# A change to a kernel

A Trainium2 kernel in Tile for eight cores. Each change is traced through the code before it is run; then its result is given, and at the end why.

## The inputs

From the reference program:

~~~python
D_MODEL = 1024
BATCH = 1
SEQ = 1024
DEPTH = 2
MIX_WIDTH = D_MODEL
A_WIDTH = MIX_WIDTH // 2
B_WIDTH = MIX_WIDTH - A_WIDTH
A_HEADS = 8
A_HEAD_DIM = A_WIDTH // A_HEADS
B_HEADS = 8
CHUNK = 128
CONV_WIDTH = 3
IN_COLS = 2 * A_WIDTH + 3 * B_WIDTH
POOL_WINDOWS = (2, 4, 8, 16)
POOL_GROUPS = len(POOL_WINDOWS)
POOL_GROUP_DIM = D_MODEL // POOL_GROUPS
N_GROUPS = 4
EXPERTS_PER_GROUP = 8
N_EXPERTS = N_GROUPS * EXPERTS_PER_GROUP
TOP_K = 2
D_EXPERT = D_MODEL // 2
DISPATCH_BLOCK = 128
EPS = 1e-6
N_EVEN = (DEPTH + 1) // 2
N_ODD = DEPTH // 2
kernel_name = "hybrid_sgu_conv_pool_hmoe_adaln"
_drawn_inputs = setup_float32
def setup_float32(seed: int = 0) -> dict:
    key = jax.random.key(0)
    ks = jax.random.split(key, 24)
    D = D_MODEL
    def nrm(k, shape, scale):
        return jax.random.normal(k, shape, jnp.float32) * scale
    gate_offset = jnp.concatenate([jnp.zeros((2 * D,), jnp.float32), jnp.ones((D,), jnp.float32),
                                   jnp.zeros((2 * D,), jnp.float32), jnp.ones((D,), jnp.float32)])
    return {
        "x": nrm(ks[0], (BATCH, SEQ, D), 1.0),
        "c": nrm(ks[1], (BATCH, D), 1.0),
        "w_ada": nrm(ks[2], (DEPTH, D, 6 * D), 0.25 * D ** -0.5),
        "b_ada": nrm(ks[3], (DEPTH, 6 * D), 0.02) + gate_offset,
        "norm_mix_g": 1.0 + nrm(ks[4], (DEPTH, D), 0.02),
        "norm_ffn_g": 1.0 + nrm(ks[5], (DEPTH, D), 0.02),
        "w_in_even": nrm(ks[6], (N_EVEN, D, IN_COLS), D ** -0.5),
        "sgu_norm_g": 1.0 + nrm(ks[7], (N_EVEN, A_WIDTH), 0.02),
        "w_spatial": nrm(ks[8], (N_EVEN, A_HEADS, CHUNK, CHUNK), CHUNK ** -0.5),
        "b_spatial": 1.0 + nrm(ks[9], (N_EVEN, A_HEADS, CHUNK), 0.02),
        "conv_w": nrm(ks[10], (N_EVEN, CONV_WIDTH, B_WIDTH), CONV_WIDTH ** -0.5),
        "w_out_even": nrm(ks[11], (N_EVEN, MIX_WIDTH, D), MIX_WIDTH ** -0.5),
        "w_pool": nrm(ks[12], (N_ODD, POOL_GROUPS, POOL_GROUP_DIM, POOL_GROUP_DIM), POOL_GROUP_DIM ** -0.5),
        "pool_scale": 1.0 + nrm(ks[13], (N_ODD, D), 0.02),
        "w_group_router": nrm(ks[14], (DEPTH, D, N_GROUPS), D ** -0.5),
        "b_group_router": nrm(ks[15], (DEPTH, N_GROUPS), 0.01),
        "w_expert_router": nrm(ks[16], (DEPTH, D, N_EXPERTS), D ** -0.5),
        "b_expert_router": nrm(ks[17], (DEPTH, N_EXPERTS), 0.01),
        "moe_w_gate": nrm(ks[18], (DEPTH, N_EXPERTS, D, D_EXPERT), D ** -0.5),
        "moe_w_up": nrm(ks[19], (DEPTH, N_EXPERTS, D, D_EXPERT), D ** -0.5),
        "moe_w_down": nrm(ks[20], (DEPTH, N_EXPERTS, D_EXPERT, D), D_EXPERT ** -0.5),
        "final_norm_g": 1.0 + nrm(ks[21], (D,), 0.02),
    }
def setup_float32(seed=0):
    import zlib
    import numpy as np
    out = dict(_drawn_inputs(seed))
    spreads = {}
    factors = {'sgu_norm_g': 8.575,
     'pool_scale': 10.155,
     'b_group_router': 26.301,
     'b_expert_router': 11.318,
     'final_norm_g': 7.581,
     'norm_ffn_g': 3.132,
     'b_spatial': 4.304}
    for name, (base, spread) in spreads.items():
        noise = np.random.default_rng([zlib.crc32(name.encode()), seed]).standard_normal(out[name].shape)
        drawn = base * np.exp(spread * noise) if base else spread * noise
        out[name] = __import__('jax').numpy.asarray(drawn.astype(out[name].dtype))
    for name, factor in factors.items():
        out[name] = (out[name] * factor).astype(out[name].dtype)
    return out
def setup_inputs():
    return {k: jnp.asarray(v).astype(jnp.bfloat16) for k, v in setup_float32(0).items()}
~~~

## The kernel

This version passes the check below. Parts that the changes do not touch are left out, as marked.

~~~python
import numpy as np
import concourse.bass as bass
from concourse import mybir
from concourse import masks
from contextlib import ExitStack, nullcontext
BF = mybir.dt.bfloat16
F16 = mybir.dt.float16
F32 = mybir.dt.float32
U32 = mybir.dt.uint32
I32 = mybir.dt.int32
ALU = mybir.AluOpType
ACTF = mybir.ActivationFunctionType
AX = mybir.AxisListType
# ... lines 14 to 18 left out
W0 = 24
# ... lines 20 to 42 left out
def kernel(tc, ins, outs):
    nc = tc.nc
    V, A, P, T, SP = nc.vector, nc.scalar, nc.gpsimd, nc.tensor, nc.sync
# ... lines 46 to 52 left out
    with ExitStack() as es:
        cp = es.enter_context(tc.sbuf_pool(name="const", bufs=1))
        wp = es.enter_context(tc.sbuf_pool(name="wts", bufs=11))
        sp = es.enter_context(tc.sbuf_pool(name="work", bufs=1))
        rp = es.enter_context(tc.sbuf_pool(name="rot", bufs=2))
        dp = es.enter_context(tc.tile_pool(name="dram", bufs=1, space=bass.MemoryType.DRAM))
        pp = es.enter_context(tc.psum_pool(name="psum", bufs=6))
        pa_pool = es.enter_context(tc.psum_pool(name="psacc", bufs=1))
        def ps(shape, dt=F32):
            return pp.tile(shape, dt, name="ps", tag="ps")
        def after(inst, *earlier):
            for e_ in earlier:
                tc.add_manual_dep(inst.ins, e_.ins.name,
                                  mybir.DependencyInfo(mybir.DependencyClass.Sync, mybir.DependencyReason.DATA), reason="load order")
# ... lines 67 to 86 left out
        ident32 = cp.tile([128, 128], F32, name="ident32")
# ... lines 88 to 95 left out
        P.affine_select(out=tri[:], in_=onesb[:], pattern=[[1, 128]], compare_op=ALU.is_gt, fill=0.0, base=0, channel_multiplier=-1)
        caus = cp.tile([128, 128], BF, name="caus")
        P.affine_select(out=caus[:], in_=onesb[:], pattern=[[1, 128]], compare_op=ALU.is_ge, fill=0.0, base=0, channel_multiplier=-1)
# ... lines 99 to 113 left out
        epsc = cp.tile([128, 1], F32, name="epsc")
# ... lines 115 to 118 left out
        junk = cp.tile([128, 1], F32, name="junk")
        c2 = cp.tile([32, 128], BF, name="c2")
        P.dma_start(out=c2[16:28, :], in_=ins["conv_w"][0].rearrange("w (k p) -> (w k) p", p=128))
        P.dma_start(out=c2[28:32, :], in_=ins["sgu_norm_g"][0].rearrange("(k p) -> k p", p=128))
        P.dma_start(out=c2[0:8, :], in_=ins["pool_scale"][0].rearrange("(k p) -> k p", p=128))
        P.dma_start(out=c2[8:16, :], in_=ins["final_norm_g"][:].rearrange("(k p) -> k p", p=128))
        wsp = sp.tile([128, 8, 128], BF, name="wsp", tag="yr3")
        P.dma_start(out=wsp[:], in_=ins["w_spatial"][0].rearrange("h t s -> t h s"))
        ctab = cp.tile([128, 65], F32, name="ctab")
        P.dma_start(out=ctab[:], in_=table[bass.ds(pid, 1), :].rearrange("a f -> (a f)").partition_broadcast(128))
# ... lines 129 to 139 left out
        def modulation(l, w, *dep):
            p_ = ps([128, 6, 2])
            for j in range(6):
                for k in range(8):
                    mm = T.matmul(p_[:, j, :], w[j // 3][:, k, (j % 3) * 128:(j % 3 + 1) * 128], chl[:, k, :], start=k == 0, stop=k == 7)
                    after(mm, *dep)
            mine = sp.tile([128, 6], F32, name="modmine%d" % l)
            red = V.tensor_reduce(mine[:], p_[:], AX.X, ALU.add)
            return red, mine
        def exchange_mod(every, mine):
            with tc.collective(replica_groups=GROUPS, shared_outs=[every[:]], sems=1) as cc:
                (recv,) = cc.sems
                inc = cc.remote_dma_broadcast_einops(every[:], mine[:], remote_sem=recv, repeat="R p f -> S p R f")
                cc.wait_inc(recv, inc, acquire=[every[:]])
        def finish_mod(l, every):
# ... lines 155 to 160 left out
            return dict(last=last, Am=Am, Bm=mod[:, 0:8], gm=mod[:, 16:24], Af=Af, Bf=mod[:, 24:32], gf=mod[:, 40:48])
        e0 = sp.tile([128, 8, 6], F32, name="modall0")
        red0, mm0 = modulation(0, wa0)
# ... lines 164 to 166 left out
        xT = sp.tile([128, 8, 130], F32, name="xT", tag="xT")
        p1 = ps([128, 8, 128], BF)
        p2 = ps([128, 8, 2], BF)
# ... lines 170 to 173 left out
        A.copy(xT[:, :, 2:130], p1[:])
        x_there = V.tensor_copy(xT[:, :, 0:2], p2[:])
# ... lines 176 to 181 left out
        wa1 = [wchunk(ins["w_ada"][1, :, i * 384:(i + 1) * 384].rearrange("(k p) f -> p k f", p=128)) for i in range(2)]
        def small(out_, in_):
            after(P.dma_start(out=out_, in_=in_), red0)
        wr = [cp.tile([128, 8, 36], BF, name="wr%d" % l) for l in range(2)]
        br = [cp.tile([1, 36], BF, name="br%d" % l) for l in range(2)]
        def load_router(l, dep):
            for out_, in_ in ((wr[l][:, :, 0:32], ins["w_expert_router"][l].rearrange("(k p) e -> p k e", p=128)),
                              (wr[l][:, :, 32:36], ins["w_group_router"][l].rearrange("(k p) e -> p k e", p=128)),
                              (br[l][:, 0:32], ins["b_expert_router"][l:l + 1, :]), (br[l][:, 32:36], ins["b_group_router"][l:l + 1, :])):
                after(P.dma_start(out=out_, in_=in_), dep)
# ... lines 192 to 197 left out
        p_ = ps([128, 128], BF)
# ... lines 199 to 202 left out
        m0 = finish_mod(0, e0)
        def rstd_of(x, n):
            sq = sp.tile([128, 8, n], BF, name="sq", tag="sq")
            A.activation(sq[:, 0:6], x[:, 0:6], ACTF.Square)
            P.tensor_tensor(sq[:, 6:8], x[:, 6:8], x[:, 6:8], ALU.mult)
            pm = ps([128, n])
            for b in range(8):
                T.matmul(pm[:], onesk[:], sq[:, b, :], start=b == 0, stop=b == 7)
            rstd = sp.tile([128, n], F32, name="rstd", tag="rstd")
            A.activation(rstd[:], pm[:], ACTF.Sqrt, bias=epsc[:])
            V.reciprocal(rstd[:], rstd[:])
            return rstd
        def rstd_tok(sq, nb):
            pm = ps([128, 1])
            for b in range(8):
                T.matmul(pm[:], sq[:, b, :], onesk[:, 0:1], start=b == 0, stop=b == 7)
            r = sp.tile([128, 1], F32, name="rtok", tag="rtok")
# ... lines 220 to 245 stand in the diff
        def row_of(dgs, out_):
            for hf in range(2):
                pt = ps([128, 512])
                for n in range(2):
                    T.matmul(pt[:], onesb[:], dgs[n][:, 4 * hf:4 * hf + 4].rearrange("p a b -> p (a b)"), start=n == 0, stop=n == 1)
                A.copy(out_[:, 512 * hf:512 * hf + 512], pt[:])
        def router_consts(l, m, *dep):
            w32 = sp.tile([128, 8, 36], F32, name="w32", tag="w32")
            after(A.copy(w32[:], wr[l][:]), *dep)
            pw = ps([1, 36])
            T.matmul(pw[:], onesb[0:1, 0:1], br[l][:], start=True, stop=False)
            for k in range(8):
                T.matmul(pw[:], m["Bf"][:, k:k + 1], w32[:, k, :], start=False, stop=k == 7)
            wrow = sp.tile([1, 36], F32, name="wrow", tag="wrow")
            A.copy(wrow[:], pw[:])
            return w32, wrow
        def router_row(wrow):
            pw2 = ps([128, 36])
            T.matmul(pw2[:], ones32[:].to_broadcast([1, 128]), wrow[:], start=True, stop=True)
            wb = sp.tile([128, 36], F32, name="wb", tag="wb")
            A.copy(wb[:], pw2[:])
            return wb
# ... lines 268 to 275 stand in the diff
        xr0 = sp.tile([128, 8, 130], F32, name="xr0", tag="big0")
        hs = [sp.tile([128, 8, 130], BF, name="h%d" % i, tag="h%s" % ("hi", "lo")[i]) for i in range(2)]
        for hf in range(2):
            bs = slice(4 * hf, 4 * hf + 4)
            V.tensor_tensor(xr0[:, bs], xT[:, bs], rstd0[:].unsqueeze(1).to_broadcast([128, 4, 130]), ALU.mult)
        for hf in range(4):
            bs = slice(2 * hf, 2 * hf + 2)
            for b in range(2 * hf, 2 * hf + 2):
                A.activation(hs[0][:, b, :], xr0[:, b, :], ACTF.Identity, bias=m0["Bm"][:, b:b + 1], scale=m0["Am"][:, b:b + 1])
                V.tensor_scalar(xr0[:, b, :], xr0[:, b, :], m0["Am"][:, b:b + 1], m0["Bm"][:, b:b + 1], ALU.mult, ALU.add)
            V.tensor_tensor(hs[1][:, bs], xr0[:, bs], hs[0][:, bs], ALU.subtract)
        pv = ps([128, 8, 64])
        for k in range(8):
# ... lines 289 to 304 stand in the diff
            for g in range(4 // per):
                p_ = ps([128, per, n])
                for mm in range(per):
                    m = g * per + mm
                    for k in range(8):
                        for s in range(2):
                            T.matmul(p_[:, mm, :], w_in[cidx][:, k, m * 128:(m + 1) * 128], hs[s][:, k, lo:130],
                                     start=k == 0 and s == 0, stop=k == 7 and s == 1)
                tiles.append(p_)
# ... lines 314 to 316 left out
        p_ = ps([128, 32], BF)
# ... lines 318 to 320 left out
        p1 = ps([128, 8, 128], BF)
        for h in range(8):
            T.transpose(p1[:, h, :], wsp[:, h, :], identb[:])
        V.tensor_tensor(wT[:], p1[:], caus[:].unsqueeze(1).to_broadcast([128, 8, 128]), ALU.mult)
        pc = dmajor(3, 130, 0)
        z = sp.tile([128, 4, 130], F32, name="z", tag="xe")
        for g in range(2):
            A.copy(z[:, 2 * g:2 * g + 2, :], pc[g][:])
        px = dmajor(4, 130, 0)
        for g in range(2):
            V.tensor_tensor(z[:, 2 * g:2 * g + 2, :], z[:, 2 * g:2 * g + 2, :], px[g][:], ALU.mult)
        V.tensor_scalar(z[:, :, 0:2], z[:, :, 0:2], flag, None, ALU.mult)
        cv = sp.tile([128, 4, 128], F32, name="cv", tag="cvt")
        for b in range(4):
            V.tensor_scalar(cv[:, b, :], z[:, b, 0:128], col2[:, 16 + b:17 + b], None, ALU.mult)
# ... lines 336 to 343 stand in the diff
            T.matmul(o, vh[:, hd, :], wT[:, hd, :], start=True, stop=False)
            T.matmul(o, vl[:, hd, :], wT[:, hd, :], start=False, stop=True)
# ... lines 346 to 352 stand in the diff
        P.tensor_tensor(yl[:, 0:4], y32[:, 0:4], yh[:, 0:4], ALU.subtract)
        (pb,) = dmajor(2, 128, 2)
        ylast = V.tensor_tensor(y32[:, 4:8, :], cv[:], pb[:], ALU.mult)
        A.copy(yh[:, 4:8], y32[:, 4:8])
        V.tensor_tensor(yl[:, 4:8], y32[:, 4:8], yh[:, 4:8], ALU.subtract)
        after(V.tensor_copy(sel[:].rearrange("p a b -> p (a b)"), sel32[:]), ylast)
# ... lines 359 to 365 stand in the diff
            for kh in range(2):
                for hf in range(2):
                    if kh == 1 and hf == 0:
# ... lines 369 to 374 stand in the diff
                            for yy in (yh, yl):
                                T.matmul(pxm[hf][:, mm, :], w_out[hf][:, k, mm * 128:(mm + 1) * 128], yy[:, k, :],
                                         start=kh == 0 and mm == 0 and k == 0 and yy is yh, stop=kh == 1 and k == 7 and yy is yl, skip_group_check=True)
        for hf in range(2):
            for mm in range(4):
                m = hf * 4 + mm
                V.scalar_tensor_tensor(xm[:, m, :], pxm[hf][:, mm, :], m0["gm"][:, m:m + 1], xT[:, m, 2:130], ALU.mult, ALU.add)
# ... lines 382 to 384 left out
                    ins["moe_w_down"][l, e].rearrange("(k p) f -> p k f", p=128))
        def load_expert(l, e, i):
            return wchunk(expert_src(l, e)[i], *hold.get((l, 3 * e + i), ()))
        def load_stream(l, e, i):
            src = expert_src(l, e)[i]
# ... lines 390 to 396 stand in the diff
            Mw = M
            if not first:
                V.tensor_scalar(inw[:], pq[:], float(W), None, ALU.is_lt)
                Mw = sp.tile([128, 8, 4], BF, name="Mw", tag="Mw")
                V.tensor_tensor(Mw[:], M[:], inw[:], ALU.mult)
            ppos = ps([128, 8, 4])
            T.matmul(ppos[:], tri[:], Mw[:], start=True, stop=False)
            for j in range(7):
                T.matmul(ppos[:, j + 1:8, :], onesb[:], Mw[:, j:j + 1, :].to_broadcast([128, 7 - j, 4]), start=False, stop=j == 6)
            pm = sp.tile([128, 8, 4], F32, name="pm", tag="pm")
            V.scalar_tensor_tensor(pm[:], ppos[:], 1.0, Mw[:], ALU.add, ALU.mult)
            tks, xr, gs, SC, Ss = [], [], [], [], []
            def rows_of():
                if first:
                    V.tensor_scalar(inw[:], pq[:], float(W), None, ALU.is_lt)
                rc = sp.tile([128, 8, 4], F32, name="rc", tag="rc")
                V.tensor_scalar(rc[:], pq[:], 12.0, 84.0, ALU.is_ge, ALU.mult)
                V.tensor_tensor(rc[:], rc[:], pq[:], ALU.add)
                V.scalar_tensor_tensor(rc[:], inw[:], -1000.0, rc[:], ALU.mult, ALU.add)
                V.scalar_tensor_tensor(tg[:, :, :, 3], rc[:], 1000.0, tile12[:], ALU.add, ALU.add)
            def gates_of(e):
                ptk = ps([128, 3])
# ... lines 419 to 422 left out
                g_ = sp.tile([128, 1], F32, name="gs", tag="gs%d" % e)
                V.tensor_scalar(g_[:], tk[:, 0:1], tk[:, 1:2], 1.0 / HID_SCALE, ALU.add, ALU.mult)
                sc = sp.tile([128, 192], F16, name="sc", tag="sc%d" % e)
                V.tensor_scalar(sc[:], iota_r[:], tk[:, 2:3], None, ALU.is_equal)
                gs.append(g_)
                SC.append(sc)
            for e in range(4):
                S = rp.tile([128, 8, 128], F16, name="S", tag="S")
                Ss.append(S)
                for j in range(8):
                    (P if j >= 6 and e == 0 else V).tensor_scalar(S[:, j, :], iota_s[:], pm[:, j, e:e + 1], None, ALU.is_equal)
                pix = ps([128, 1])
                for j in range(8):
                    T.matmul(pix[:], S[:, j, :], tg[:, j, e, 0:1], start=j == 0, stop=j == 7)
                ix = sp.tile([128, 1], U32, name="ix", tag="ix%d" % e)
                V.tensor_copy(ix[:], pix[:])
                if e == 0:
                    ready()
                xr_ = rp.tile([128, 1024], F16, name="xr", tag="xr%d" % (e % 2))
                P.indirect_dma_start(out=xr_[:], out_offset=None, in_=hd[:],
                                     in_offset=bass.IndirectOffsetOnAxis(ap=ix[:, 0:1], axis=0))
                xr.append(xr_)
                if e == 0:
                    if first:
                        late_masks()
                    rows_of()
                if l == 0 and first and e == 3:
# ... lines 450 to 453 left out
            U = sp.tile([96, 2, 4, 128], F16, name="U", tag="U")
            def rows_back():
                pqo = ps([128, 32])
                T.matmul(pqo[:], tri[:], Mo[:], start=True, stop=True)
                qo = sp.tile([128, 32], BF, name="qo", tag="qo")
                V.scalar_tensor_tensor(qo[:], pqo[:], 1.0, Mo[:], ALU.add, ALU.mult)
                pqt = ps([32, 128], BF)
# ... lines 461 to 464 left out
            def rows_back2(qt):
                pQ = ps([96, 4, 128])
                for e in range(4):
                    T.matmul(pQ[:, e, :], sel[:, e, :], qt[:], start=True, stop=True)
                for b in range(2):
                    V.tensor_scalar(U[:, b], pQ[:], cmpq[:, b:b + 1], None, ALU.is_equal)
                if W == 16:
                    V.tensor_scalar(qmask[:], pQ[:], 16.5, None, ALU.is_lt)
# ... lines 473 to 479 stand in the diff
                incs = []
                def transposes(e):
                    pt = ps([128, 8, 128], F16)
                    for k in range(8):
                        T.transpose(pt[:, k, :], xr[e][:, k * 128:(k + 1) * 128], ident16[:])
                    xg = rp.tile([128, 8, 128], F16, name="xg", tag="xg")
                    A.copy(xg[:, 0:4], pt[:, 0:4])
                    st[e]["got"] = got = V.tensor_copy(xg[:, 4:8], pt[:, 4:8])
                    if first and e == 0:
                        for i in range(6 if l == 0 else 9, 12):
                            hold[(l, i)] = (got,)
                    st[e]["xg"] = xg
                def proj(e, i):
                    w_ = weights(l, e, i)
                    p_ = ps([128, 4, 128])
                    xg = st[e]["xg"]
                    for f in range(4):
                        for k in range(8):
                            T.matmul(p_[:, f, :], w_[:, k, f * 128:(f + 1) * 128], xg[:, k, :], start=k == 0, stop=k == 7)
                    if i == 0:
                        sa = rp.tile([128, 4, 128], F32, name="sa", tag="sa")
                        silu = A.activation(sa[:], p_[:], ACTF.Silu)
                        if l == 0 and first and e == 2:
                            after(SP.dma_start(out=wpl[:], in_=ins["w_pool"][0].rearrange("g (k p) e -> p g k e", p=128)), st[e]["got"])
                        st[e]["sa"] = sa
                        if l == 0 and first and e == 3:
                            hold[(1, 0)] = (silu,)
                    else:
                        hid = rp.tile([128, 4, 128], F16, name="hid", tag="hid")
                        for hf in range(2):
                            V.scalar_tensor_tensor(hid[:, 2 * hf:2 * hf + 2], st[e]["sa"][:, 2 * hf:2 * hf + 2], HID_SCALE,
                                                   p_[:, 2 * hf:2 * hf + 2], ALU.mult, ALU.mult)
                        st[e]["hid"] = hid
                def down(e):
                    wd = weights(l, e, 2)
                    hid = st[e]["hid"]
                    y16 = rp.tile([128, 1024], F16, name="y16", tag="y16")
                    for hf in range(2):
# ... lines 518 to 527 stand in the diff
                    ys = rp.tile([96, 2, 1024], F16, name="ys", tag="ys")
                    for hf in range(2):
                        for b in range(2):
                            pc_ = ps([96, 512])
                            T.matmul(pc_[:], SC[e][:, b * 96:(b + 1) * 96], y16[:, hf * 512:(hf + 1) * 512], start=True, stop=True)
                            if b == 0:
                                A.copy(ys[:, b, hf * 512:(hf + 1) * 512], pc_[:])
                            else:
                                last = V.tensor_copy(ys[:, b, hf * 512:(hf + 1) * 512], pc_[:])
                    incs.append(cc.remote_dma_broadcast_einops(recv[e][:], ys[:], remote_sem=cc.sems[e],
                                                               rearrange="R (S a) b f -> S (R a) b f", sizes=dict(a=12)))
# ... lines 539 to 548 stand in the diff
                qt = rows_back()
                proj(0, 1)
                rows_back2(qt)
                for e in range(1, 4):
                    proj(e, 0)
                    down(e - 1)
# ... lines 555 to 558 left out
                    if e == 1 and first and l == 0:
                        second_layer_consts(3, st[2]["got"])
                    if e == 2 and first and l == 0:
                        second_layer_consts(1, st[3]["got"])
                down(3)
                if first:
                    unpack(0)
                last_ys = send(3)
                if between is not None:
                    between()
                    tc.mark_branch_hint_location("more%d" % l, engines=[PE])
                    if l == 0:
                        second_layer_consts(2)
# ... lines 572 to 589 stand in the diff
                    A.activation(xA[:, b, :], xm[:, b, :], ACTF.Copy, scale=m["Af"][:, b:b + 1])
                else:
                    (P if b in (1, 3) else V).tensor_scalar(xA[:, b, :], xm[:, b, :], m["Af"][:, b:b + 1], None, ALU.mult)
                if b % 2 == 1:
                    A.activation(sq[:, b - 1:b + 1], xm[:, b - 1:b + 1], ACTF.Square)
            mine = sp.tile([128, 1024], F16, name="mine", tag="mine")
            hd = dp.tile([1024, 1024], F16, name="hd%d" % l)
            ga = sp.tile([128, 8, 32], F32, name="ga", tag="ga")
            shared = [hd[:], ga[:]]
            cstack = ExitStack()
            if extra is not None:
                shared.append(extra[0][:])
            cc = cstack.enter_context(tc.collective(replica_groups=GROUPS, shared_outs=shared, sems=4))
            cstack.enter_context(tc.manual_schedule(engines={POOL}))
            xts = [ps([128, 4, 128]) for _ in range(2)]
            pr = ps([128, 36])
            for b in range(8):
                T.transpose(xts[b // 4][:, b % 4, :], xA[:, b, :], ident32[:])
                T.matmul(pr[:], xA[:, b, :], w32[:, b, :], start=b == 0, stop=b == 7)
                if b == 5:
                    rt = rstd_tok(sq, 8)
            A.activation(junk[:], rt[:], ACTF.Exp, scale=0.0)
            for hf in range(2):
                V.scalar_tensor_tensor(mine[:, 512 * hf:512 * hf + 512], xts[hf][:].rearrange("p a b -> p (a b)"), rt[:],
                                       bbc[:, 512 * hf:512 * hf + 512], ALU.mult, ALU.add)
            ih0 = cc.remote_dma_broadcast_einops(hd[:, 0:512], mine[:, 0:512], remote_sem=cc.sems[0], repeat="R p f -> S (R p) f")
            logits = V.scalar_tensor_tensor(lg[:, 0:36], pr[:], rt[:], wb[:], ALU.mult, ALU.add)
# ... lines 617 to 624 left out
            A.activation(eg[:], lg[:, 32:36], ACTF.Exp, bias=ngm[:])
# ... lines 626 to 630 left out
            V.tensor_tensor(em[:], lg[:, 0:32].rearrange("p (g e) -> p g e", g=4), pen[:].unsqueeze(2).to_broadcast([128, 4, 8]), ALU.add)
# ... lines 632 to 639 left out
            A.activation(ed[:], e8[:, 1:2], ACTF.Exp, bias=ngm2[:])
            V.max_index(j8[:], e8[:], emf)
            V.tensor_copy(jf[:], j8[:, 0:2])
            V.tensor_reduce(gsum[:], eg[:], AX.X, ALU.add)
            den = sp.tile([128, 1], F32, name="den", tag="den")
            V.scalar_tensor_tensor(den[:], ed[:], 1.0, gsum[:], ALU.add, ALU.mult)
            g1 = sp.tile([128, 1], F32, name="g1", tag="g1")
            g2 = sp.tile([128, 1], F32, name="g2", tag="g2")
            V.reciprocal(g1[:], den[:])
# ... lines 649 to 653 left out
            gates = V.tensor_tensor(gd[:], gd[:], gd2[:], ALU.add)
            A.activation(junk[:], ed[:], ACTF.Silu, scale=0.0)
            if l == 0:
                for i in range(5, 6):
                    hold[(l, i)] = (gates,)
            if extra is not None:
                e1_, mm1_ = extra[0], extra[1](logits)
                ie = cc.remote_dma_broadcast_einops(e1_[:], mm1_[:], remote_sem=cc.sems[3], repeat="R p f -> S p R f")
            ig = cc.remote_dma_broadcast_einops(ga[:], gd[:], remote_sem=cc.sems[1], repeat="R p f -> S p R f")
            ih1 = cc.remote_dma_broadcast_einops(hd[:, 512:1024], mine[:, 512:1024], remote_sem=cc.sems[2], repeat="R p f -> S (R p) f")
            cc.wait_inc(cc.sems[1], ig, acquire=[ga[:]])
            def ready():
                cc.wait_inc(cc.sems[0], ih0, acquire=[hd[:, 0:512]])
                cc.wait_inc(cc.sems[2], ih1, acquire=[hd[:, 512:1024]])
                if extra is not None:
                    cc.wait_inc(cc.sems[3], ie, acquire=[e1_[:]])
                cstack.close()
            M = sp.tile([128, 8, 4], BF, name="M", tag="M")
            V.tensor_scalar(M[:], ga[:, :, bass.ds(pid * 4, 4)], 0.0, None, ALU.is_gt)
            Mo = sp.tile([128, 32], BF, name="Mo", tag="Mo")
            def late_masks():
                gmy = sp.tile([128, 8, 4], F32, name="gmy", tag="gmy")
                V.tensor_copy(gmy[:], ga[:, :, bass.ds(pid * 4, 4)])
# ... lines 677 to 683 stand in the diff
            box = []
            def check_counts():
                V.tensor_scalar(Mall[:], ga[:], 0.0, None, ALU.is_gt)
                pcn = ps([128, 8, 32])
                T.matmul(pcn[:], onesb[:], Mall[:], start=True, stop=True)
                V.tensor_reduce(cn[:, 0:1], pcn[:].rearrange("p a b -> p (a b)"), AX.X, ALU.max)
                ce = sp.tile([128, 32], F32, name="ce", tag="ce")
                V.tensor_reduce(ce[:], pcn[:].rearrange("p j e -> p e j"), AX.X, ALU.add)
                V.tensor_reduce(cn[:, 1:2], ce[:], AX.X, ALU.max)
                V.tensor_scalar(cn[:, 0:1], cn[:, 0:1], W0 + 0.5, None, ALU.is_gt)
                V.scalar_tensor_tensor(cn[:, 2:3], cn[:, 1:2], 128.5, cn[:, 0:1], ALU.is_gt, ALU.add)
# ... lines 695 to 701 stand in the diff
                T.matmul(pq[:], tri[:], Mall[:], start=True, stop=True)
                pf = ps([128, 8, 32])
# ... lines 704 to 710 stand in the diff
                V.tensor_tensor(left[:], left[:], lq[:], ALU.max)
                V.tensor_tensor(Mall[:], left[:], Mall[:], ALU.mult)
                V.tensor_copy(M[:], Mall[:, :, bass.ds(pid * 4, 4)])
                V.tensor_copy(Mo[:], Mall[:, bass.ds(pid, 1), :].rearrange("p a e -> p (a e)"))
                pcn2 = ps([128, 8, 32])
                T.matmul(pcn2[:], onesb[:], Mall[:], start=True, stop=True)
                V.tensor_reduce(cn[:, 0:1], pcn2[:].rearrange("p a b -> p (a b)"), AX.X, ALU.max)
                V.tensor_scalar(lq[:, 0, 0:8], iota_e[:, 0:8], 16.0, cn[:, 0:1], ALU.mult, ALU.is_lt)
                V.tensor_reduce(cn[:, 1:2], lq[:, 0, 0:8], AX.X, ALU.add)
# ... lines 720 to 736 stand in the diff
        def second_layer_consts(part, *dep):
            if part == 0:
                m1.update(finish_mod(1, e1))
# ... lines 740 to 749 stand in the diff
            band = cp.tile([128, 4, 128], BF, name="band")
            bandh = cp.tile([128, 4, 16], BF, name="bandh")
            dg = sp.tile([128, 4, 16], F32, name="dg")
            after(V.reciprocal(dg[:], ctab[:, 0:64].rearrange("p (g t) -> p g t", g=4)), *dep)
            Aw = cp.tile([128, 8], F32, name="Aw")
            act52 = cp.tile([128, 52], F32, name="act52")
            gps = cp.tile([128, 8], F32, name="gps")
            after(V.tensor_tensor(gps[:], m1["gm"], col2[:, 0:8], ALU.mult), *dep)
            for g, w in enumerate((2, 4, 8, 16)):
                after(P.affine_select(out=band[:, g, :], in_=caus[:], pattern=[[-1, 128]], compare_op=ALU.is_ge, fill=0.0, base=w - 1, channel_multiplier=1), *dep)
                after(P.affine_select(out=bandh[:, g, :], in_=onesb[:, 0:16], pattern=[[-1, 16]], compare_op=ALU.is_ge, fill=0.0, base=w - 129, channel_multiplier=1), *dep)
                after(P.tensor_scalar(Aw[:, 2 * g:2 * g + 2], m1["Am"][:, 2 * g:2 * g + 2], 1.0 / w, None, ALU.mult), *dep)
                for i in range(2):
                    b, o = 2 * g + i, HO[g] + i * HW[g]
                    P.tensor_scalar(act52[:, o:o + HW[g]], onesb[:, 0:HW[g]], Aw[:, b:b + 1], flag, ALU.mult, ALU.mult)
            for g, w in enumerate((2, 4, 8, 16)):
                V.scalar_tensor_tensor(band[:, g, 16:128], identb[:, 16:128], -float(w), band[:, g, 16:128], ALU.mult, ALU.add)
                V.tensor_tensor(dg[:, g, :], dg[:, g, :], identb[:, 0:16], ALU.mult)
                V.scalar_tensor_tensor(band[:, g, 0:16], dg[:, g, :], -float(w), band[:, g, 0:16], ALU.mult, ALU.add)
# ... lines 769 to 783 stand in the diff
                b, o = 2 * g + i, HO[g] + i * HW[g]
                for n, tok in enumerate(toks):
                    T.matmul(ph[:, o:o + HW[g]], tok[:, b, :], m1["bandh"][:, g, 0:HW[g]], start=n == 0, stop=n == 1)
        halm = sp.tile([128, 52], F32, name="halm")
        halsend = A.copy(halm[:], ph[:])
        hal = sp.tile([128, 8, 52], F32, name="hal")
        with tc.collective(replica_groups=GROUPS, shared_outs=[hal[:]], sems=1) as cc:
            inc = cc.remote_dma_broadcast_einops(hal[:], halm[:], remote_sem=cc.sems[0], repeat="R p f -> S p R f")
# ... lines 792 to 794 left out
        for g in (2, 3, 0, 1):
            pb_ = ps([128, 2, 128])
            for i in range(2):
                for n, tok in enumerate(toks):
                    T.matmul(pb_[:, i, :], tok[:, 2 * g + i, :], m1["band"][:, g, :], start=n == 0, stop=n == 1)
            for i in range(2):
# ... lines 801 to 806 stand in the diff
        for i in range(5, 9):
            hold[(1, i)] = (got_halo,)
        V.tensor_copy(hxs[0][:], hx[:])
        V.tensor_tensor(hxs[1][:], hx[:], hxs[0][:], ALU.subtract)
        xm1 = sp.tile([128, 8, 128], F32, name="xm1", tag="xm")
        pxm = [pa_pool.tile([128, 4, 128], F32, name="pxm%d" % i, tag="pacc%d" % i) for i in range(2)]
        for g in (2, 3, 0, 1):
            for mm in range(2):
                n = 0
                for k in range(2):
                    for yy in (plh, pll):
                        T.matmul(pxm[g // 2][:, 2 * (g % 2) + mm, :], wpl[:, g, k, mm * 128:(mm + 1) * 128], yy[:, 2 * g + k, :],
                                 start=g % 2 == 0 and mm == 0 and n == 0, stop=False, skip_group_check=True)
                        n += 1
        for g in (2, 3, 0, 1):
            w = HW[g]
            for mm in range(2):
                for k in range(2):
                    o = HO[g] + k * w
                    for yy in hxs:
                        T.matmul(pxm[g // 2][:, 2 * (g % 2) + mm, 0:w], wpl[:, g, k, mm * 128:(mm + 1) * 128], yy[:, o:o + w],
                                 start=False, stop=True, skip_group_check=True)
            if g % 2 == 1:
                gg = g - 1
                fx = pxm[g // 2][:].rearrange("p (g i) t -> p g i t", g=2)[:, :, :, 0:16]
# ... lines 832 to 844 stand in the diff
            incs = [cc.remote_dma_broadcast_einops(oh[i][:], omine[:, i * 512:(i + 1) * 512], remote_sem=cc.sems[i], repeat="R p f -> S p R f") for i in range(2)]
            for i in range(2):
                cc.wait_inc(cc.sems[i], incs[i], acquire=[oh[i][:]])
        for i in range(2):
            (SP if i == 0 else A).dma_start(out=out[0, :, i * 512:(i + 1) * 512].rearrange("(r p) d -> p r d", p=128), in_=oh[i][:])
~~~

## The check

Each version is built for the chip and then run in the instruction-level simulator with its race detector on. The run must end, and the outputs must be finite and agree with the reference within bounds. A version can fail by a data race, a semaphore race, a deadlock, NaN or inf, wrong values, a read of memory that it has not written, or a refusal by the build. The simulator fills memory that was never written with NaN and refuses most reads of bytes that still belong to an earlier tile. Tile gives a tile its slot at its first write; tiles of one tag take their slots in the order in which the code first writes them, while other ready work may be reordered; a deadlock over slots is found when the kernel is built.

## Change 1, to the kernel above

~~~diff
--- before.py
+++ after.py
@@ -220,26 +220,13 @@
             A.activation(r[:], pm[:], ACTF.Sqrt, bias=epsc[:])
             V.reciprocal(r[:], r[:])
             return r
-        def squares(x):
-            sq = sp.tile([128, 8, 128], BF, name="sq", tag="sq")
-            for b in range(0, 8, 2):
-                A.activation(sq[:, b:b + 2], x[:, b:b + 2], ACTF.Square)
-            return sq
-        def to_tokens(x):
-            pts = []
-            for hf in range(2):
-                pt = ps([128, 4, 128])
-                for b in range(4):
-                    T.transpose(pt[:, b, :], x[:, 4 * hf + b, :], ident32[:])
-                pts.append(pt)
-            return pts
-        def row_diag(cols, dep=(), eng=None):
+        def row_diag(cols, dep=(), eng=None, tag="S"):
             ch = sp.tile([128, 8, 2], BF, name="rowc", tag="rowc")
             after(V.tensor_copy(ch[:, :, 0], cols), *dep)
             V.tensor_tensor(ch[:, :, 1], cols, ch[:, :, 0], ALU.subtract)
             dgs = []
             for n in range(2):
-                dg_ = rp.tile([128, 8, 128], BF, name="rowd", tag="S")
+                dg_ = rp.tile([128, 8, 128], BF, name="rowd", tag=tag)
                 (eng or V).tensor_tensor(dg_[:], identb[:].unsqueeze(1).to_broadcast([128, 8, 128]), ch[:, :, n].unsqueeze(2).to_broadcast([128, 8, 128]), ALU.mult)
                 dgs.append(dg_)
             return dgs
@@ -268,8 +255,8 @@
         def hilo(h, shape, dt, nm):
             hi = sp.tile(shape, dt, name=nm + "hi", tag=("v" if nm == "v" else "h") + "hi")
             lo = sp.tile(shape, dt, name=nm + "lo", tag=("v" if nm == "v" else "h") + "lo")
-            A.copy(hi[:], h[:])
-            V.tensor_tensor(lo[:], h[:], hi[:], ALU.subtract)
+            A.copy(hi[:], h)
+            V.tensor_tensor(lo[:], h, hi[:], ALU.subtract)
             return hi, lo
         A.activation(junk[:], cs[:, 0:1], ACTF.Sqrt, scale=0.0, bias=epsc[:])
         rstd0 = rstd_of(xT[:], 130)
@@ -289,16 +276,19 @@
             for s in range(2):
                 T.matmul(pv[:].rearrange("p h d -> p (h d)"), hs[s][:, k, 2:130], w_in[1][:, k, :],
                          start=k == 0 and s == 0, stop=k == 7 and s == 1)
-        vsq = sp.tile([128, 8, 64], F32, name="vsq", tag="m2k_a")
-        A.activation(vsq[:], pv[:], ACTF.Square)
+        mixt = sp.tile([128, 2, 512], F32, name="mixt", tag="mixt")
+        vsq = mixt[:, 0, :].rearrange("p (h d) -> p h d", h=8)
+        A.activation(vsq, pv[:], ACTF.Square)
         vss = sp.tile([128, 8], F32, name="vss")
-        V.tensor_reduce(vss[:], vsq[:], AX.X, ALU.add)
+        V.tensor_reduce(vss[:], vsq, AX.X, ALU.add)
         vrs = sp.tile([128, 8], F32, name="vrs")
         A.activation(vrs[:], vss[:], ACTF.Sqrt, scale=1.0 / 64.0, bias=epsc[:])
         V.reciprocal(vrs[:], vrs[:])
-        vn = sp.tile([128, 8, 64], F32, name="vn", tag="m2k_b")
-        V.tensor_tensor(vn[:], pv[:], vrs[:].unsqueeze(2).to_broadcast([128, 8, 64]), ALU.mult)
+        vn = mixt[:, 1, :].rearrange("p (h d) -> p h d", h=8)
+        V.tensor_tensor(vn, pv[:], vrs[:].unsqueeze(2).to_broadcast([128, 8, 64]), ALU.mult)
         vh, vl = hilo(vn, [128, 8, 64], BF, "v")
+        dg0 = row_diag(m0["Bf"])
+        dgf0 = row_diag(m0["gf"], tag="xg")
         def dmajor(cidx, n, lo):
             tiles = []
             per = 4 if n == 128 else 2
@@ -336,8 +326,8 @@
             V.scalar_tensor_tensor(cv[:, b, :], z[:, b, 1:129], col2[:, 20 + b:21 + b], cv[:, b, :], ALU.mult, ALU.add)
             V.scalar_tensor_tensor(cv[:, b, :], z[:, b, 2:130], col2[:, 24 + b:25 + b], cv[:, b, :], ALU.mult, ALU.add)
         (pu,) = dmajor(0, 128, 2)
-        u = sp.tile([128, 4, 128], F32, name="u", tag="m2k_a")
-        A.copy(u[:], pu[:])
+        u = mixt[:, 0, :].rearrange("p (h d) -> p h d", h=4)
+        A.copy(u, pu[:])
         psv = ps([128, 4, 128])
         for hd in range(8):
             o = psv[(hd % 2) * 64:(hd % 2) * 64 + 64, hd // 2, :]
@@ -346,7 +336,7 @@
         y32 = sp.tile([128, 8, 128], F32, name="y32", tag="big1")
         for b in range(4):
             V.scalar_tensor_tensor(y32[:, b, :], psv[:, b, :], col2[:, 28 + b:29 + b], bsp[:, b, :], ALU.mult, ALU.add)
-        V.tensor_tensor(y32[:, 0:4, :], y32[:, 0:4, :], u[:], ALU.mult)
+        V.tensor_tensor(y32[:, 0:4, :], y32[:, 0:4, :], u, ALU.mult)
         yh = sp.tile([128, 8, 128], BF, name="yh", tag="mine")
         yl = sp.tile([128, 8, 128], BF, name="yl", tag="yr0")
         A.copy(yh[:, 0:4], y32[:, 0:4])
@@ -359,7 +349,7 @@
         load_router(1, ylast)
         after(P.dma_start(out=gfin[:], in_=ins["final_norm_g"][:].partition_broadcast(128)), ylast)
         bbc0 = sp.tile([128, 1024], F32, name="bbc", tag="wf")
-        dg0 = row_diag(m0["Bf"], (ylast,), P)
+        gfr0 = sp.tile([128, 1024], F32, name="gfr", tag="big1")
         xm = sp.tile([128, 8, 128], F32, name="xm0", tag="xm")
         pxm = [pa_pool.tile([128, 4, 128], F32, name="pxm%d" % i, tag="pacc%d" % i) for i in range(2)]
         with tc.manual_schedule(engines={PE}):
@@ -369,6 +359,7 @@
                         w32_0, wrow0 = router_consts(0, m0, ylast)
                     if kh == 1 and hf == 1:
                         row_of(dg0, bbc0)
+                        row_of(dgf0, gfr0)
                         mc0 = bbc0, w32_0, router_row(wrow0)
                     for mm in range(4):
                         for k in range(4 * kh, 4 * kh + 4):
@@ -390,7 +381,7 @@
             t = sp.tile([128, src.shape[1], src.shape[2]], BF, name="wf", tag="wf")
             SP.dma_start(out=t[:], in_=src)
             return t
-        def dispatch_round(l, first, W, M, Mo, hd, ready, xm, m, weights, late_masks=None, between=None, box=None):
+        def dispatch_round(l, first, W, M, Mo, hd, ready, xmt, gfr, weights, late_masks=None, between=None, box=None):
             pq = ps([128, 8, 4])
             T.matmul(pq[:], tri[:], M[:], start=True, stop=True)
             inw = sp.tile([128, 8, 4], F32, name="inw", tag="inw")
@@ -473,7 +464,7 @@
                     V.tensor_tensor(U[:, 1], U[:, 1], qmask[:], ALU.mult)
             recv = [sp.tile([96, 2, 1024], F16, name="yr", tag="yr%d" % e) for e in range(4)]
             if first:
-                pacc = [pa_pool.tile([128, 4, 128], F32, name="pacc%d" % i, tag="pacc%d" % i) for i in range(2)]
+                pacc = [pa_pool.tile([128, 512], F32, name="pacc%d" % i, tag="pacc%d" % i) for i in range(2)]
             with tc.collective(replica_groups=GROUPS, shared_outs=[t[:] for t in recv], sems=4) as cc, \
                     tc.manual_schedule(engines={PE}):
                 st = [dict() for _ in range(4)]
@@ -518,10 +509,7 @@
                         py = ps([128, 512])
                         for f in range(4):
                             T.matmul(py[:], hid[:, f, :], wd[:, f, hf * 512:(hf + 1) * 512], start=f == 0, stop=f == 3)
-                        if hf == 0:
-                            A.activation(y16[:, 0:512], py[:], ACTF.Copy, scale=gs[e][:])
-                        else:
-                            V.tensor_scalar(y16[:, 512:1024], py[:], gs[e][:], None, ALU.mult)
+                        V.scalar_tensor_tensor(y16[:, 512 * hf:512 * hf + 512], py[:], gs[e][:], gfr[:, 512 * hf:512 * hf + 512], ALU.mult, ALU.mult)
                     st[e]["y16"] = y16
                 def send(e):
                     y16 = st[e]["y16"]
@@ -539,10 +527,9 @@
                     return last
                 def unpack(e):
                     cc.wait_inc(cc.sems[e], incs[e], acquire=[recv[e][:]])
-                    for d in range(8):
+                    for hf in range(2):
                         for b in range(2):
-                            T.matmul(pacc[d // 4][:, d % 4, :], recv[e][:, b, d * 128:(d + 1) * 128], U[:, b, e, :],
-                                     start=e == 0 and b == 0 and d % 4 == 0, stop=e == 3 and b == 1, skip_group_check=True)
+                            T.matmul(pacc[hf][:], U[:, b, e, :], recv[e][:, b, hf * 512:(hf + 1) * 512], start=e == 0 and b == 0, stop=e == 3 and b == 1)
                 transposes(0)
                 proj(0, 0)
                 transposes(1)
@@ -572,18 +559,18 @@
                         for i in range(1, 5):
                             hold[(1, i)] = (last_ys, box[1])
                 if not first:
-                    pacc = [ps([128, 4, 128]) for _ in range(2)]
+                    pacc = [ps([128, 512]) for _ in range(2)]
                     unpack(0)
                 for e in range(1, 4):
                     unpack(e)
             if first:
                 return pacc
-            for d in range(8):
-                V.scalar_tensor_tensor(xm[:, d, :], pacc[d // 4][:, d % 4, :], m["gf"][:, d:d + 1], xm[:, d, :], ALU.mult, ALU.add)
+            for hf in range(2):
+                V.tensor_tensor(xmt[:, 512 * hf:512 * hf + 512], pacc[hf][:], xmt[:, 512 * hf:512 * hf + 512], ALU.add)
         hold = {}
         def moe(l, xm, m, mc, extra=None):
             bbc, w32, wb = mc
-            xA = sp.tile([128, 8, 128], F32, name="xA", tag="big0")
+            xA = sp.tile([128, 8, 128], F32, name="xA", tag="big%d" % l)
             sq = sp.tile([128, 8, 128], BF, name="sq", tag="sq")
             for b in range(8):
                 if b in (0, 2, 4):
@@ -677,7 +664,17 @@
                 V.tensor_copy(tg[:, :, :, 1], gmy[:])
                 V.tensor_tensor(tg[:, :, :, 2], gmy[:], tg[:, :, :, 1], ALU.subtract)
                 V.tensor_scalar(Mo[:], gd[:], 0.0, None, ALU.is_gt)
-            xe = sp.tile([128, 8, 128], F32, name="xe%d" % l, tag="xe")
+            if l == 0:
+                gfr = gfr0
+            else:
+                gfr = sp.tile([128, 1024], F32, name="gfr", tag="xT")
+                row_of(m["dgf"], gfr)
+            xmt = sp.tile([128, 1024], F32, name="xmt", tag="mixt")
+            for hf in range(2):
+                pt = ps([128, 4, 128])
+                for b in range(4):
+                    after(T.transpose(pt[:, b, :], xm[:, 4 * hf + b, :], ident32[:]), logits)
+                after(A.copy(xmt[:, 512 * hf:512 * hf + 512], pt[:].rearrange("p a b -> p (a b)")), gates)
             Mall = sp.tile([128, 8, 32], BF, name="Mall", tag="Mall")
             cn = sp.tile([128, 3], F32, name="cn", tag="cn")
             oint = sp.tile([128, 1], I32, name="oint", tag="oint")
@@ -695,7 +692,7 @@
                 done = V.tensor_copy(oint[:], cn[:, 2:3])
                 box.append(nc.values_load(oint[0:1, 0:1], min_val=0, max_val=2, skip_runtime_bounds_check_because="a sum of two comparisons"))
                 box.append(done)
-            pacc = dispatch_round(l, True, W0, M, Mo, hd, ready, xm, m, load_expert, late_masks, check_counts, box)
+            pacc = dispatch_round(l, True, W0, M, Mo, hd, ready, xmt, gfr, load_expert, late_masks, check_counts, box)
             ov = box[0]
             with tc.If(ov > 0, preferred_fallthrough_block=True, label="more%d" % l):
                 pq = ps([128, 8, 32])
@@ -704,7 +701,7 @@
                 T.matmul(pf[:], tri[:], Mall[:], start=True, stop=False)
                 for j in range(7):
                     T.matmul(pf[:, j + 1:8, :], onesb[:], Mall[:, j:j + 1, :].to_broadcast([128, 7 - j, 32]), start=False, stop=j == 6)
-                left = sp.tile([128, 8, 32], F32, name="left", tag="big0")
+                left = sp.tile([128, 8, 32], F32, name="left", tag="hhi")
                 lq = sp.tile([128, 8, 32], F32, name="lq", tag="sq")
                 V.tensor_scalar(left[:], pq[:], W0 - 0.5, None, ALU.is_gt)
                 V.tensor_scalar(lq[:], pf[:], 127.5, None, ALU.is_gt)
@@ -720,17 +717,24 @@
                 V.tensor_copy(oint[:], cn[:, 1:2])
                 nr = nc.values_load(oint[0:1, 0:1], min_val=0, max_val=8, skip_runtime_bounds_check_because="a sum of eight comparisons")
                 with tc.For_i(0, nr, 1) as _r:
-                    dispatch_round(l, False, 16, M, Mo, hd, lambda: None, xm, m, load_stream)
+                    dispatch_round(l, False, 16, M, Mo, hd, lambda: None, xmt, gfr, load_stream)
                     for X, n in ((M, 32), (Mo, 32)):
                         pz = ps([128, 32])
                         fl = X[:].rearrange("p a b -> p (a b)") if X is M else X[:]
                         T.matmul(pz[:], tri[:], fl, start=True, stop=True)
                         V.scalar_tensor_tensor(fl, pz[:], 15.5, fl, ALU.is_gt, ALU.mult)
-            for d in range(8):
-                V.scalar_tensor_tensor(xe[:, d, :], pacc[d // 4][:, d % 4, :], m["gf"][:, d:d + 1], xm[:, d, :], ALU.mult, ALU.add)
-                if d == 0:
-                    A.activation(junk[:], xe[:, 0, 0:1], ACTF.Sqrt, scale=0.0, bias=epsc[:])
-            return xe
+            A.activation(junk[:], epsc[:], ACTF.Sqrt, scale=0.0, bias=epsc[:])
+            sq = sp.tile([128, 1024], BF, name="sqt", tag="sq")
+            ss = sp.tile([128, 2], F32, name="ss", tag="ss")
+            for hf in range(2):
+                cols = slice(512 * hf, 512 * hf + 512)
+                V.tensor_tensor(xmt[:, cols], pacc[hf][:], xmt[:, cols], ALU.add)
+                A.activation(sq[:, cols], xmt[:, cols], ACTF.Square, accum_out=ss[:, hf:hf + 1])
+            rt = sp.tile([128, 1], F32, name="rtok", tag="rtok")
+            V.tensor_tensor(rt[:], ss[:, 0:1], ss[:, 1:2], ALU.add)
+            A.activation(rt[:], rt[:], ACTF.Sqrt, scale=1.0 / 1024.0, bias=epsc[:])
+            V.reciprocal(rt[:], rt[:])
+            return xmt, rt
         HW = (1, 3, 7, 15)
         HO = (0, 2, 8, 22)
         m1 = {}
@@ -740,10 +744,11 @@
                 return
             if part == 1:
                 m1["w32"], m1["wrow"] = router_consts(1, m1, *dep)
-                m1["bbc"] = sp.tile([128, 1024], F32, name="bbc", tag="big1")
+                m1["bbc"] = sp.tile([128, 1024], F32, name="bbc", tag="big0")
                 row_of(m1["dg"], m1["bbc"])
                 return
             if part == 2:
+                m1["dgf"] = row_diag(m1["gf"], dep, P)
                 m1["mc"] = m1["bbc"], m1["w32"], router_row(m1["wrow"])
                 return
             m1["dg"] = row_diag(m1["Bf"], dep, P)
@@ -769,15 +774,13 @@
             m1.update(band=band, bandh=bandh, Aw=Aw, act52=act52, gps=gps)
         wpl = sp.tile([128, 4, 2, 256], BF, name="wpl", tag="xT")
         e1 = sp.tile([128, 8, 6], F32, name="modall1")
-        xe = moe(0, xm, m0, mc0, extra=(e1, lambda g: modulation(1, wa1, g)[1]))
+        xet, rt1 = moe(0, xm, m0, mc0, extra=(e1, lambda g: modulation(1, wa1, g)[1]))
         toks = [sp.tile([128, 8, 128], BF, name="tok%d" % i, tag="h%s" % ("hi", "lo")[i]) for i in range(2)]
-        sq1 = squares(xe)
-        rt1 = rstd_tok(sq1, 8)
-        xts = to_tokens(xe)
         for hf in (1, 0):
             bs = slice(4 * hf, 4 * hf + 4)
-            A.activation(toks[0][:, bs], xts[hf][:], ACTF.Copy, scale=rt1[:])
-            V.scalar_tensor_tensor(toks[1][:, bs], xts[hf][:], rt1[:], toks[0][:, bs], ALU.mult, ALU.subtract)
+            src = xet[:, 512 * hf:512 * hf + 512].rearrange("p (a b) -> p a b", a=4)
+            A.activation(toks[0][:, bs], src, ACTF.Copy, scale=rt1[:])
+            V.scalar_tensor_tensor(toks[1][:, bs], src, rt1[:], toks[0][:, bs], ALU.mult, ALU.subtract)
         ph = ps([128, 52])
         for g in range(4):
             for i in range(2):
@@ -801,6 +804,12 @@
                 b = 2 * g + i
                 A.activation(plh[:, b, :], pb_[:, i, :], ACTF.Copy, scale=m1["Aw"][:, b:b + 1])
                 V.scalar_tensor_tensor(pll[:, b, :], pb_[:, i, :], m1["Aw"][:, b:b + 1], plh[:, b, :], ALU.mult, ALU.subtract)
+        xe = sp.tile([128, 8, 128], F32, name="xe", tag="xe")
+        for hf in (1, 0):
+            pt = ps([128, 4, 128])
+            for b in range(4):
+                T.transpose(pt[:, b, :], xet[:, (4 * hf + b) * 128:(4 * hf + b + 1) * 128], ident32[:])
+            A.copy(xe[:, 4 * hf:4 * hf + 4], pt[:])
         hx = sp.tile([128, 52], F32, name="hx")
         hxs = [sp.tile([128, 52], BF, name="hx%d" % i) for i in range(2)]
         got_halo = V.tensor_tensor(hx[:], hal[:, bass.ds(prev, 1), :].rearrange("p o f -> p (o f)"), m1["act52"][:], ALU.mult)
@@ -832,13 +841,10 @@
                 V.tensor_tensor(fx, fx, ctab[:, gg * 16:gg * 16 + 32].rearrange("p (g t) -> p g t", g=2).unsqueeze(2).to_broadcast([128, 2, 2, 16]), ALU.mult)
                 for m in range(2 * gg, 2 * gg + 4):
                     V.scalar_tensor_tensor(xm1[:, m, :], pxm[g // 2][:, m % 4, :], m1["gps"][:, m:m + 1], xe[:, m, :], ALU.mult, ALU.add)
-        xf = moe(1, xm1, m1, m1["mc"])
-        sqf = squares(xf)
-        rtf = rstd_tok(sqf, 8)
-        xts = to_tokens(xf)
+        xft, rtf = moe(1, xm1, m1, m1["mc"])
         omine = sp.tile([128, 1024], BF, name="omine", tag="mine")
         for hf in range(2):
-            V.scalar_tensor_tensor(omine[:, 512 * hf:512 * hf + 512], xts[hf][:].rearrange("p a b -> p (a b)"), rtf[:],
+            V.scalar_tensor_tensor(omine[:, 512 * hf:512 * hf + 512], xft[:, 512 * hf:512 * hf + 512], rtf[:],
                                    gfin[:, 512 * hf:512 * hf + 512], ALU.mult, ALU.mult)
         oh = [wp.tile([128, 8, 512], BF, name="oh", tag="w") for _ in range(2)]
         with tc.collective(replica_groups=GROUPS, shared_outs=[t[:] for t in oh], sems=2) as cc:
~~~

### Trace

**Step 1. The diff in order.**
- `squares` and `to_tokens` are removed; `row_diag` gains `tag="S"`, in pool `rp` (bufs=2).
- `hilo` takes an access pattern instead of a tile.
- `vsq`, `vn`, `u` become views of one `mixt` tile (2×512 fp32).
- `dg0` moves up; a new `dgf0` takes tag "xg".
- `gfr0` takes "big1"; `row_of(dgf0, gfr0)` runs inside the PE-ordered block.
- `dispatch_round` takes `xmt, gfr`; `down` multiplies by `gfr`; `unpack` swaps operands and `pacc` becomes [128,512].
- `xA` takes "big%d"; `left` takes "hhi"; layer 1's `bbc` takes "big0".
- Layer 1's `gfr` takes "xT", filled from `m["dgf"]`; `xmt` takes "mixt".
- The end of `moe` returns `xmt, rt`; `sqt` takes "sq".
- `second_layer_consts(2)` gains `m1["dgf"] = row_diag(m1["gf"], dep, P)`.
- `toks`, `xe` and `omine` read token-major data.

**Step 2. mixt.** Does `vsq` or `vn` collide with `u`? `vsq` fills columns 0..511 and `vn` 512..1023. `u` rewrites the first half after `V.tensor_reduce(vss[:], vsq, ...)`; both are views of one tile, so that write is ordered behind that read. Later `xmt` takes the slot after `V.tensor_tensor(y32[:, 0:4, :], ..., u, ALU.mult)`, the last read. The size is 4096 B, against two former tiles of 2048 B each. Settled by the shared tile.

**Step 3. dg0 and dgf0.** `dg0` fills both "S" slots and `dgf0` both "xg" slots (2048 B each, the size of an fp16 `xg`). Their readers, `row_of(dg0, bbc0)` and `row_of(dgf0, gfr0)`, stand before `moe(0, ...)`, where the first `S` and `xg` are written. `rowc` has one slot: `dgf0`'s `ch` waits for `dg0`'s two products, which come earlier. Nothing blocks here.

**Step 4. big0, big1, hhi, xT.**
- big1 holds `y32`, then `gfr0`, then layer 1's `xA`. `y32`'s last printed reads are the `yh`/`yl` operations before `row_of`; `gfr0`'s last reads are in `down` of layer 0, loop rounds included, before `xA` of layer 1.
- big0 holds `xr0`, `xA` of layer 0, then layer 1's `bbc`.
- hhi holds `hs[0]`, `left`, `toks[0]`, `left`; each ends before the next starts.
- xT holds `xT`, `wpl`, then layer 1's `gfr`. `wpl` is last read in the `pxm` matmuls, ahead of `moe(1, ...)`.

None of these tags is held across a later claimant in the printed lines.

**Step 5. unpack and down.** `U[:, b, e, :]` is [96,128] stationary and `recv` [96,512] moving, giving [128,512] fp32, one bank. The start occurs once per `hf`, at e=0 and b=0, in separate banks, so no group clears another's bits; the Trainium skill's PSUM page says a starting matmul clears its whole bank in the quadrants written. In `down`, `py` is the only PSUM tensor input and `gfr` is in SBUF, which is legal for the Vector engine. Multiplying by gf per column before the scatter equals scaling afterwards. The arithmetic holds.

**Step 6. xmt and the overflow rounds.** `xmt` is written from transposes of `xm` before `dispatch_round`; loop rounds add into it and the tail adds the first round's `pacc`. Every column is written before those reads. Each of the two `accum_out` columns of `ss` is written before `V.tensor_tensor(rt[:], ss[:, 0:1], ss[:, 1:2], ALU.add)`. Values close.

**Step 7. The life of m1["dgf"].** Which slots does it hold, and until when?
- Its writer, in part 2, is `m1["dgf"] = row_diag(m1["gf"], dep, P)` with the default tag: two tiles `rp.tile([128, 8, 128], BF, name="rowd", tag="S")`. Pool `rp` is opened with `bufs=2`, so they take both slots.
- Part 2 is called in layer 0's first round: `if between is not None:` ... `if l == 0: second_layer_consts(2)`.
- Before it, the round's four `S` tiles are finished, and `m1["dg"]` (both "S" slots) is read by `row_of(m1["dg"], m1["bbc"])` in part 1, called at e==2. So `dgf` itself gets its slots.
- The only printed reader is `row_of(m["dgf"], gfr)` under the `else` of `if l == 0`, therefore in `moe(1, ...)`.

**Step 8. Is "S" requested in between?** After the first round, `moe(0)` traces `with tc.If(ov > 0, ...)` and `with tc.For_i(0, nr, 1)`, whose body is `dispatch_round(l, False, 16, ...)`. That body runs `for e in range(4): S = rp.tile([128, 8, 128], F16, name="S", tag="S")`, and each `S` is written by `tensor_scalar(S[:, j, :], ...)`.
- Trip e=0: slots 0 and 1 both hold `dgf` halves. The first write of `S` needs one released, and a release depends on all accessors, the matmuls of layer 1's `row_of` among them.
- Trips e=1 to e=3 wait behind e=0.
- The loop is traced whatever `ov` is at run time, so the slot request exists in the build.

**Step 9. Can order save it?** Could `S` be written before `dgf`? Tiles of one tag are first written in code order, and `dgf` comes first. Could layer 1's `row_of` matmuls be hoisted ahead of the loop? Their output `pt` is tag "ps", whose earlier claimants include the loop's own `pq`, `ppos` and `pix`; and instructions inside the If form a unit that outside ones do not enter. `gfr` also needs the slot of `wpl`, which is read by matmuls that feed `xm1`, the input of `moe(1)`. So the reader stays behind the loop and the loop waits for the reader: a cycle. The old code did not have it, because its only second-layer use of `row_diag`, `m1["dg"]`, was read within the same first round.

**Step 10. Remaining places.** `xe` takes tag "xe" after `z`; its [128,8,128] fp32 has the size of the former `xe`. `omine` reads `xft` and `gfin`, both in SBUF. Removing `squares` and `to_tokens` removes only data dependencies, which the new views carry afresh.

**Step 11. Forecast.** The values, shapes and other tags hold. The one fault is certain on every schedule: both "S" slots are held by `m1["dgf"]` across a loop that needs them, while the releasing reads lie after the loop. The build should find this slot deadlock before anything runs.

Verdict before the run: it deadlocks (chance of passing: 4 in 100).

### Result

The version deadlocked.

~~~text
concourse.bass_interp.DeadlockException: Deadlock detected!
Tile S_1951 (needed by I-1889, BassTileConditionalBlock from kernel.py::697) is waiting for a slot of tag 'S' (without tag= or offset=, a tile's tag is its name) of pool 'rot' (bufs=2); all of that tag's slots are held by rowd_1865, rowd_1867.
If the tiles on a line above must be live at the same time, raise bufs= for their tag or give some of them another tag.
Core 0, ins I-2636, InstTensorTensor from kernel.py::731 deadlocked waiting for instruction I-2625, InstTensorTensor from kernel.py::569 to complete in instruction I-2636
Core 0, ins I-2637, InstActivation from kernel.py::732 deadlocked waiting for instruction I-2636, InstTensorTensor from kernel.py::731 to complete in instruction I-2637
Core 0, ins I-2637, InstActivation from kernel.py::732 deadlocked waiting for instruction I-1904, InstTensorScalarPtr from kernel.py::707 to start in instruction I-2637
Core 0, ins I-2638, InstTensorTensor from kernel.py::731 deadlocked waiting for instruction I-2626, InstTensorTensor from kernel.py::569 to complete in instruction I-2638
Core 0, ins I-2639, InstActivation from kernel.py::732 deadlocked waiting for instruction I-2638, InstTensorTensor from kernel.py::731 to complete in instruction I-2639
Core 0, ins I-2639, InstActivation from kernel.py::732 deadlocked waiting for instruction I-1904, InstTensorScalarPtr from kernel.py::707 to start in instruction I-2639
Core 0, ins I-2641, InstTensorTensor from kernel.py::734 deadlocked waiting for instruction I-2639, InstActivation from kernel.py::732 to complete in instruction I-2641
Core 0, ins I-2641, InstTensorTensor from kernel.py::734 deadlocked waiting for instruction I-2637, InstActivation from kernel.py::732 to complete in instruction I-2641
Core 0, ins I-2642, InstActivation from kernel.py::735 deadlocked waiting for instruction I-2641, InstTensorTensor from kernel.py::734 to complete in instruction I-2642
[cut]
~~~

## Trying a fix

Steps 7 to 9 found it: S_1951, needed by conditional block I-1889 (line 697), wants a slot of tag 'S' that rowd_1865 and rowd_1867, the two halves of m1["dgf"], hold until moe(1). The tail waits at lines 731 to 735 follow; the rest is cut.

~~~diff
--- before.py
+++ after.py
@@ -669,5 +669,5 @@
             else:
                 gfr = sp.tile([128, 1024], F32, name="gfr", tag="xT")
-                row_of(m["dgf"], gfr)
+                row_of(row_diag(m["gf"], (gates,)), gfr)
             xmt = sp.tile([128, 1024], F32, name="xmt", tag="mixt")
             for hf in range(2):
@@ -749,5 +749,4 @@
                 return
             if part == 2:
-                m1["dgf"] = row_diag(m1["gf"], dep, P)
                 m1["mc"] = m1["bbc"], m1["w32"], router_row(m1["wrow"])
                 return
~~~

Both diagonal halves are now written and read in moe(1), after layer 0's conditional block and before layer 1's first S, so neither slot is held across a loop. No space is added. The products run on the Vector engine, outside the Pool's manual order, and wait only for the earlier gates. What remains is a second fault hidden by the first: another held tag, or the float16 rounding after the gf factor. None shows in the printed lines. Chance of passing: 84 in 100.

The patched version passed the check.

The passing run shows that the build orders the whole kernel and that its values agree with the reference within the check's bounds; the patched version was not run on a chip. The patch cures the fault for the check. It gives up preparing `dgf` on the Pool in layer 0's round; the dependency on `gates` is not needed for the cure. The forecast's "wait only for the earlier gates" is false: the products also need free `rowc` and "S" slots.

## Why change 1 failed

A slot is released only after every accessor of its tile, and a conditional block is ordered as one unit, whatever `ov` is at run time; both follow from how Tile schedules, and the message names the block as what waits and the two `rowd` tiles as the holders. Before the change no diagonal outlived layer 0's first round: `m1["dg"]` was read there by `row_of(m1["dg"], m1["bbc"])`.

On a chip. The build stops while the instructions are being ordered, so no program exists and nothing reaches a chip.

The trace in hindsight. The forecast was right, and by the real cause: steps 7 and 8 decided it, naming both slots, the late reader and the conditional loop between. Step 9 rested on the unit scheduling of the If and on code order of first writes; the message, which names the conditional block as the waiting instruction, agrees with the first. Its remark that `gfr` needs the slot of `wpl` does not bear on the cycle: it holds back the copies into `gfr`, not the `row_of` matmuls, which are the reads that release `dgf`. The failing run settled no doubt about values closed in steps 2 to 6 and 10, since nothing ran. The patched version keeps those lines and passes, which supports their closing under the check. Steps 4 and 6 lean on printed lines only, with some neighbouring lines left out. Step 10 is wrong that removing `squares` and `to_tokens` removes only data dependencies: it also removes their claims on the tags "sq" and "ps", which does not touch the fault.

To carry over. When a tile under a shared tag is written well before its last read, list every claim on that tag in between, including claims inside conditional blocks and loops that may never run, and check at least that the tiles still held at each claim leave it a slot out of `bufs`; for claims inside such a block, which is ordered as one unit, this alone may not be enough.
